# Two-layer transformer trunk with windowed and latent attention, gates and per-layer embeddings

A Trainium2 kernel in Tile, and a series of changes to it. Each change is traced through the code, then its result is given.

The kernel runs a sliding-window attention layer (`phase_a1`, `phase_a2`) and a dense latent-attention layer (`phase_b1`, `phase_b2`, `Dense`), each closed by a `Post` phase that gates, projects, normalises and adds. Most matrix products run on TensorE as three passes over a high and a low `F32R` part; ScalarE and VectorE empty PSUM, GpSimd takes some subtractions, and DMAs pass results between phases through DRAM scratch such as `a_o` and `b_o`. SBUF is `ident` and four large blocks, `R`, `X`, `Y` and `F`, in which `k.at` and `Ring` hand out fixed spots, and PSUM is eight banks handed out by `Banks`. In the attention phases a `Plan` sorts steps by a time number and calls them in that order. Tile then keeps accesses to the same bytes in that program order, so a spot is safe when its last reader is called before its next writer.

## The inputs

The reference program's inputs, by name, type and shape:

~~~text
x: float32 [1, 2048, 1024]
p: float32 [2, 1, 2048, 256]
norm_g: float32 [2, 1024]
a_w_in: float32 [1, 1024, 2560]
a_sink: float32 [1, 16]
a_w_out: float32 [1, 1024, 1024]
b_w_in: float32 [1, 1024, 1696]
b_q_norm: float32 [1, 384]
b_w_qb: float32 [1, 384, 1536]
b_kv_norm: float32 [1, 256]
b_w_kvb: float32 [1, 256, 2048]
b_w_out: float32 [1, 1024, 1024]
ple_w: float32 [2, 256, 1024]
ple_norm_g: float32 [2, 1024]
ple_w_gate: float32 [2, 1024, 1024]
final_norm_g: float32 [1024]
~~~

## The kernel

This version passes the check below. Parts that the changes do not touch are left out, as marked.

~~~python
import math
import concourse.bass as bass
import concourse.tile as tile
from concourse import mybir
from concourse._compat import with_exitstack
F32 = mybir.dt.float32
F32R = mybir.dt.float32r
AF = mybir.ActivationFunctionType
ALU = mybir.AluOpType
AX = mybir.AxisListType
ET = mybir.EngineType
ENGINES = {ET.PE, ET.Activation, ET.DVE, ET.Pool}
PSUM = bass.MemoryType.PSUM
DRAM = bass.MemoryType.DRAM
P = 128
D = 1024
T = 2048
NT = T // P
NC8 = D // P
TG = 512
NG = T // TG
HEADS = 16
EPS = 1e-6
W3 = 384
SCALE_A = 64 ** -0.5
SCALE_B = 96 ** -0.5
BLOCKS = {"R": (128, F32R), "X": (16, F32R), "Y": (16, F32R), "F": (47, F32)}
MAXAT, EXPAT, EXPBY, DENAT_A, TURNAT, TURNBY, PARTAT, MIXAT, FINAT = 0.1, 4.5, 0.75, 0.5, 8.7, 1.33, 0.1, 3, 2
PLEAT, PLEBY, RESTAT, RESTBY = 0.6, 4, 0.4, 0.8
PT, PO_LOAD, PO_GZBY, PO_GATE, PO_GBY, PO_GZ, PO_CUT, PO_RES = 21.8, -30, 2.25, -22, 1.5, 1.5, -12.5, -12
PO_F1, PO_ADD, PO_NORM, PO_TURN, PO_PLE, PO_B0, PO_SIG, PO_STORE = 6.1, 5.3, 12, 27.05, 27, 33.1, 5.3, 46
WA = [(-22, 2.8, 38, "pool"), (-19, 2.8, 38, "pool")] + [
    (-14 + 1.5 * c, 2.8, 38 if c % 2 else 4, "pool") for c in range(6)
]
GA = [(1, 2.7, 38, "act_pool"), (4, 2.7, 22, "act_dve"), (4, 4, 38, "act_pool"), (8.5, 3.7, 22, "act_dve")] + [
    (12.6, 2.7, 30, "act_pool"), (12.8, 2.9, 34, "act_dve"), (12.9, 4, 22, "act_pool"), (15.6, 3, 30, "act_dve")
]
PA_AT, PA_G, PA_1, PA_Z1 = 3, 8.5, -2, 1.6
PA_0 = (-13.5, -4.4, -1.5, -1, -1.2, 1, 1.5, 2.5, -0.3)
WB = [(-160 + 18 * c, 8, (42, 4)[c % 2], "act_dve" if c % 2 else "act_pool") for c in range(8)]
GB = [(-24, 8, 38, "act_dve"), (-14, 8, 38, "act_dve")] + [
    (1 + 2 * c, 2.8, (22, 42)[c % 2], "act_dve" if c % 2 else "act_pool") for c in range(5)
] + [(13, 2.8, 42, "act_dve")]
PB_AT, PB_G = 4, 1
VLAG, ACCAT, DENAT, RECIPAT = 3, 3.4, 8.4, 14.4
KAT = (5, 13)
def fv(ap):
    return ap.bitcast(F32)
class Ring:
    def __init__(self, k, *spots):
        self.k, self.spots, self.n = k, spots, 0
    def tile(self, shape, dtype=F32):
        self.n += 1
        return self.k.at(self.spots[(self.n - 1) % len(self.spots)], shape, dtype)
class Banks:
    def __init__(self, k, lo, hi):
        self.k, self.lo, self.hi, self.n = k, lo, hi, lo
    def next(self):
        b = self.n
        self.n = self.lo + (b + 1 - self.lo) % (self.hi - self.lo)
        return self.k.ps[:, b, :]
class Small:
    def __init__(self, k, lo, hi):
        self.k, self.at, self.hi, self.rings = k, lo, hi, {}
    def tile(self, key, n=1):
        if key not in self.rings:
            self.rings[key] = Ring(self.k, *(("F", self.at + i * n / 256) for i in range(4)))
            self.at += n / 64
            assert self.at <= self.hi
        return self.rings[key].tile([P, n])
class Plan:
    def __init__(self, k):
        self.k, self.steps = k, []
    def add(self, t, f, *args):
        self.steps.append((t, f, args))
    def run(self):
        with self.k.tc.manual_schedule(engines=ENGINES):
            for _, f, args in sorted(self.steps, key=lambda e: e[0]):
                f(*args)
class K:
    def __init__(self, nc, tc, a, ctx):
        self.nc, self.tc, self.a = nc, tc, a
        self.pool = ctx.enter_context(tc.tile_pool(name="sb", bufs=1, reuse_waits="tile"))
        self.ident = self.pool.tile([P, P], F32, name="ident")
        self.blocks = {}
        for n, (kb, dt) in BLOCKS.items():
            self.block(n, dt)
        nc.sync.dma_start(self.ident, a["c_ident"])
        pp = ctx.enter_context(tc.tile_pool(name="banks", bufs=1, space=PSUM))
        self.ps = pp.tile([P, 8, 512], F32, name="ps")
        self.small = Small(self, 46, 47)
        dr = ctx.enter_context(tc.tile_pool(name="scratch", bufs=1, space=DRAM))
        mk = lambda n, s: dr.tile(s, F32, name=n)
        self.a_qs = mk("a_qs", [HEADS, P, T])
        self.a_kh = mk("a_kh", [4, 64, T])
        self.a_kl = mk("a_kl", [4, 64, T])
        self.a_v = mk("a_v", [T, 4, 2, 64])
        self.a_z = mk("a_z", [D, T])
        self.a_o = mk("a_o", [D, T])
        self.ple = [mk("ple0", [T, D]), mk("ple1", [T, D])]
        self.h1 = mk("h1", [T, D])
        self.b_c = mk("b_c", [2, 2, P, T])
        self.b_kr = mk("b_kr", [2, 32, T])
        self.b_z = mk("b_z", [D, T])
        self.b_q = mk("b_q", [HEADS, 2, 64, T])
        self.b_qr = mk("b_qr", [2, 4, P, T])
        self.b_v = mk("b_v", [HEADS, T, 2, 64])
        self.b_o = mk("b_o", [D, T])
        self.a_rden = mk("a_rden", [HEADS, T])
        self.b_den = mk("b_den", [HEADS, T])
        self.b_rden = mk("b_rden", [HEADS, T])
    def block(self, n, dt):
        self.blocks[n] = self.pool.tile([P, BLOCKS[n][0] * 256], dt, name="blk" + n, tag="blk" + n)
    def at(self, spot, shape, dtype=F32):
        n, kb = spot
        lo, size = int(kb * 256), math.prod(shape[1:])
        assert lo + size <= BLOCKS[n][0] * 256, spot
        b = self.blocks[n]
        v = b[0 : shape[0], lo : lo + size]
        if dtype != b.dtype:
            v = v.bitcast(dtype)
        if len(shape) > 2:
            d = " ".join(f"d{i}" for i in range(len(shape) - 1))
            v = v.rearrange(f"p ({d}) -> p {d}", **{f"d{i}": s for i, s in enumerate(shape[1:])})
        return v
    def ring(self, *spots):
        return Ring(self, *spots)
    def fring(self, *kbs):
        return Ring(self, *(("F", kb) for kb in kbs))
    def banks(self, lo, hi):
        return Banks(self, lo, hi)
    def split_sbuf(self, src, hi, lo, pool_lo=True):
        nc = self.nc
        nc.scalar.copy(hi, src)
        eng = nc.gpsimd if pool_lo else nc.vector
        eng.tensor_tensor(out=lo, in0=src, in1=fv(hi), op=ALU.subtract)
    def split_psum(self, src, hi, lo):
        nc = self.nc
        nc.scalar.copy(hi, src)
        nc.vector.tensor_tensor(out=lo, in0=src, in1=fv(hi), op=ALU.subtract)
    def rstd(self, src, n, junk, key):
        nc = self.nc
        ss = self.small.tile("ss" + key)
        nc.scalar.activation(junk, src, AF.Square, accum_out=ss)
        v = self.small.tile("v" + key)
        nc.vector.tensor_scalar(out=v, in0=ss, scalar1=1.0 / n, scalar2=EPS, op0=ALU.mult, op1=ALU.add)
        r = self.small.tile("r" + key)
        nc.scalar.activation(r, v, AF.Sqrt)
        nc.vector.reciprocal(r, r)
        w = self.small.tile("w" + key)
# ... lines 151 to 153 left out
        return r
    def norm_to(self, dst, src, n, g, key):
        r = self.rstd(src, n, dst, key)
        self.nc.vector.scalar_tensor_tensor(
            out=dst, in0=src, scalar=r, in1=g, op0=ALU.mult, op1=ALU.mult
        )
    def transposed(self, psp, src, hi, lo):
        nc = self.nc
        for half in range(2):
# ... lines 163 to 168 left out
    def mm3(self, out, pairs, first=True, last=True):
        mm = self.nc.tensor.matmul
        n = len(pairs)
        for i, ((lh, ll), (rh, rl)) in enumerate(pairs):
            mm(out, lhsT=lh, rhs=rh, start=(first and i == 0), stop=False)
            mm(out, lhsT=lh, rhs=rl, start=False, stop=False)
            mm(out, lhsT=ll, rhs=rh, start=False, stop=(last and i == n - 1))
    def bcast_load(self, dst, row):
        self.nc.sync.dma_start(dst, row.unsqueeze(0).broadcast_to([P, row.shape[0]]))
def phase_a1(k):
# ... lines 179 to 186 left out
    def tiles(tg):
        for i in range(4):
            xt = xts.tile([P, D])
# ... lines 190 to 192 left out
            xg = xgs.tile([P, D])
# ... lines 194 to 196 left out
    def weights(ch, blk):
        wh = k.at((blk, 0), [P, NC8, 256], F32R)
        wl = k.at((blk, 8), [P, NC8, 256], F32R)
        src = w_in[:, ch * 256 : (ch + 1) * 256].rearrange("(c p) n -> p c n", p=P)
        for half in range(2):
            s = slice(4 * half, 4 * half + 4)
            wf = stage.tile([P, 4, 256])
            nc.sync.dma_start(wf, src[:, s, :])
            k.split_sbuf(wf, wh[:, s, :], wl[:, s, :])
        return wh, wl
    def product(w, s, tg, ps, cs=range(NC8)):
        wh, wl = w
        sl = slice(s * P, (s + 1) * P)
        k.mm3(ps, [((wh[:, c, sl], wl[:, c, sl]), (uh[tg][:, c, :], ul[tg][:, c, :])) for c in cs], cs[0] == 0, cs[-1] == NC8 - 1)
    def hilo(ps, dst_hi, dst_lo):
        h = ehs.tile([P, TG], F32R)
        l = els.tile([P, TG], F32R)
        k.split_psum(ps, h, l)
        for i in range(2):
            nc.scalar.dma_start(dst_hi[i], fv(h[64 * i : 64 * i + 64, :]))
            nc.scalar.dma_start(dst_lo[i], fv(l[64 * i : 64 * i + 64, :]))
    def keys(w, s, tg):
        tok = slice(tg * TG, (tg + 1) * TG)
        ps = mps.next()
        product(w, s, tg, ps)
        hilo(ps, [k.a_kh[2 * s + i, :, tok] for i in range(2)], [k.a_kl[2 * s + i, :, tok] for i in range(2)])
    def values(w, t):
# ... lines 224 to 227 left out
        vt = vts.tile([P, 4, 2, 64], F32R)
        k.split_psum(ps[:, :256].rearrange("p (g d) -> p g d", g=4), vt[:, :, 0, :], vt[:, :, 1, :])
        nc.scalar.dma_start(k.a_v[t * P : (t + 1) * P], fv(vt))
    def queries(w, ch, s, tg):
        tok = slice(tg * TG, (tg + 1) * TG)
        h0 = 2 * (2 * ch + s)
        ps = mps.next()
        product(w, s, tg, ps)
        hilo(ps, [k.a_qs[h0 + i, 0:64, tok] for i in range(2)], [k.a_qs[h0 + i, 64:128, tok] for i in range(2)])
    def gates(ps, ch, s, tg):
        r0 = (2 * ch + s) * P
        zt = zts.tile([P, TG])
        nc.scalar.activation(zt, ps, AF.Silu)
        nc.scalar.dma_start(k.a_z[r0 : r0 + P, tg * TG : (tg + 1) * TG], zt)
# ... lines 242 to 270 left out
    for s in range(2):
        ps = last.next()
        for cs in (range(0, 3), range(3, 6), range(6, 8)):
            rest.append((product, w, s, NG - 1, ps, cs))
        rest.append((gates, ps, 3, s, NG - 1))
    return rest
def phase_a2(k, rest, post):
    nc, a = k.nc, k.a
    sets = [[k.at(("R", kb), sh, F32R) for kb, sh in zip(kbs, ([P, 4, 4 * P], [64, 4, 4 * P], [P, 4, 4, P]))]
            for kbs in ((0, 8, 16), (96, 104, 112))]
    qas = Ring(k, ("R", 64), ("R", 120))
    pwh, pwl = [k.at(("R", kb), [P, 2, 2, D], F32R) for kb in (24, 40)]
    phs, pls = k.ring(("R", 56), ("R", 58)), k.ring(("R", 60), ("R", 62))
    pbh, pbl = k.ring(*(("R", 72 + 2 * i) for i in range(6))), k.ring(*(("R", 84 + 2 * i) for i in range(6)))
    bias = {}
    plos, pts, t1s = k.fring(0, 4), k.fring(38, 40), k.fring(32, 34, 36)
    lgs_ = k.fring(*(8 + 1.5 * i for i in range(16)))
    rel = k.at(("F", 42), [P, W3])
    rss = k.fring(44, 44.5)
    small = Small(k, 45, 46)
    sink, sink_s = small.tile("sink", HEADS), small.tile("sink_s", HEADS)
    s_ps, t_ps, o_ps, p_ps = k.banks(0, 3), k.banks(3, 5), k.banks(5, 7), k.banks(7, 8)
    def setup():
        nc.sync.dma_start(rel, a["c_rel"])
        k.bcast_load(sink, a["a_sink"][0])
        nc.vector.tensor_scalar_mul(sink_s, sink, 1.0 / SCALE_A)
    def make_bias(blk, heads):
        k.block(blk, F32)
        for i, h in enumerate(heads):
            bias[h] = k.at((blk, 1.5 * i), [P, W3])
            nc.gpsimd.tensor_scalar_mul(bias[h], rel, -(2.0 ** (-8.0 * (h + 1) / HEADS)) / SCALE_A)
    def load_keys(b):
        k0, k1 = max(b - 1, 0), min(b + 3, NT)
        n = k1 - k0
        tok = slice(k0 * P, k1 * P)
# ... lines 306 to 311 left out
    def ple_weight(i, c):
        pw = plos.tile([P, D])
        nc.sync.dma_start(pw, a["ple_w"][i][c * P : (c + 1) * P, :])
        k.split_sbuf(pw, pwh[:, i, c, :], pwl[:, i, c, :])
    pst = {}
    def ple_load(t):
        tok = slice(t * P, (t + 1) * P)
        pt = pts.tile([P, 2, 2, P])
        for i in range(2):
            nc.sync.dma_start(pt[:, i], a["c_pT"][i][:, tok].rearrange("(c p) t -> p c t", p=P))
        pst[t] = pt
    def ple_split(t):
        ph, pl = phs.tile([P, 2, 2, P], F32R), pls.tile([P, 2, 2, P], F32R)
        nc.gpsimd.tensor_copy(ph, pst[t])
        nc.gpsimd.tensor_tensor(out=pl, in0=pst[t], in1=fv(ph), op=ALU.subtract)
        pst[t] = (ph, pl)
    def ple_half(t, i, hf):
        ph, pl = pst[t]
        if hf == 0:
            pst["o"] = plos.tile([P, D])
        ot = pst["o"]
        sl = slice(hf * 512, (hf + 1) * 512)
        ps = p_ps.next()
        k.mm3(ps, [((ph[:, i, c, :], pl[:, i, c, :]), (pwh[:, i, c, sl], pwl[:, i, c, sl])) for c in range(2)])
        nc.scalar.copy(ot[:, sl], ps)
        if hf:
            nc.sync.dma_start(k.ple[i][t * P : (t + 1) * P], ot)
    bst = {}
    def prep(b):
        k0, k1 = max(b - 1, 0), min(b + 2, NT)
        nk = k1 - k0
        c0 = (k0 - (b - 1)) * P
        w = nk * P
        if b % 2 == 0:
            bst[-1] = load_keys(b)
        base, kk, kl, vv = bst[-1]
        keys = slice((k0 - base) * P, (k1 - base) * P)
        qa = qas.tile([P, HEADS, P], F32R)
        nc.sync.dma_start(fv(qa), k.a_qs[:, :, b * P : (b + 1) * P].rearrange("h p t -> p h t"))
        bst[b] = (qa, small.tile("rd", HEADS), kk, kl, vv, k0 - base, nk, c0, w, keys)
    groups = [(b, g) for b in range(NT) for g in range(4)]
    gst = {}
    def score(n, j):
# ... lines 355 to 361 left out
    def maxes(n, j):
        b, g = groups[n]
        c0, w = bst[b][7:9]
        if j == 0:
            gst[n] = ([], small.tile("mx", 4))
        lgs, mx = gst[n]
        h = 4 * g + j
        sp = gst.pop((n, "s", j))
        lg = lgs_.tile([P, W3])
        nc.vector.tensor_tensor_reduce(
            out=lg[:, :w], in0=sp[:, :w], in1=bias[h][:, c0 : c0 + w], scale=1.0,
            scalar=sink_s[:, h : h + 1], op0=ALU.add, op1=ALU.max, accum_out=mx[:, j : j + 1],
        )
        lgs.append(lg)
        if j == 3:
            nm, es = small.tile("nm", 4), small.tile("es", 4)
            nc.vector.tensor_scalar_mul(nm, mx, -SCALE_A)
            nc.vector.tensor_tensor(out=es, in0=sink[:, 4 * g : 4 * g + 4], in1=nm, op=ALU.add)
            gst[n] = (lgs, nm, es, small.tile("den", 4))
# ... lines 381 to 389 left out
    def denom(n):
        b, g = groups[n]
        lgs, nm, es, den = gst[n]
        rd = bst[b][1][:, 4 * g : 4 * g + 4]
        nc.vector.tensor_tensor(out=rd, in0=den, in1=es, op=ALU.add)
        nc.vector.reciprocal(rd, rd)
    def turn(n, i):
        lgs = gst[n][0]
        tp = t_ps.next()
        for j in range(4):
            nc.tensor.transpose(tp[:, j * P : (j + 1) * P], lgs[j][:, i * P : (i + 1) * P], k.ident)
        gst[n, i] = (tp, pbh.tile([P, 512], F32R), pbl.tile([P, 512], F32R))
    def part(n, i):
        k.split_psum(*gst[n, i])
    def mix(n, i):
        b, g = groups[n]
        vv, kb, nk = bst[b][4:7]
        if i == 0:
            gst[n, "o"] = o_ps.next()
        op = gst[n, "o"]
        _, ph, pl = gst.pop((n, i))
        v = vv[:, kb + i, g, :]
        nc.tensor.matmul(op, lhsT=v, rhs=ph, start=(i == 0), stop=False)
        nc.tensor.matmul(op, lhsT=v, rhs=pl, start=False, stop=(i == nk - 1))
    def finish(n):
        b, g = groups[n]
        rdb = bst[b][1]
        tok = slice(b * P, (b + 1) * P)
        op = gst.pop((n, "o"))
        t1 = t1s.tile([64, 512])
        nc.scalar.copy(t1, op[64:128, :])
        nc.vector.tensor_tensor(out=t1, in0=op[0:64, :], in1=t1, op=ALU.add)
        nc.sync.dma_start(
            k.a_o[256 * g : 256 * g + 256, tok].rearrange("(h d) t -> d h t", d=64),
            t1.rearrange("d (h t) -> d h t", h=4),
        )
        if g == 3:
            rp = t_ps.next()
            nc.tensor.transpose(rp[:HEADS, :P], rdb, k.ident)
            rs = rss.tile([HEADS, P])
            nc.scalar.copy(rs, rp[:HEADS, :P])
            nc.sync.dma_start(k.a_rden[:, tok], rs)
    setup()
    prep(0)
# ... lines 434 to 462 left out
class Post:
    def __init__(self, k, layer, wo, wg, sets, o_dram, rden, z_dram, w_out, resid, out, final):
        self.k, self.layer, self.final = k, layer, final
        self.o_dram, self.rden, self.z_dram, self.resid, self.out = o_dram, rden, z_dram, resid, out
        self.srcs = (w_out, k.a["ple_w_gate"][layer])
        self.spots = (wo, wg)
        self.ohs, self.ols = k.ring(*(s[0] for s in sets)), k.ring(*(s[1] for s in sets))
        self.ofs, self.gzs, self.xrs = k.fring(0, 4), k.fring(8, 10, 12), k.fring(14, 18, 22)
        self.hgs, self.plts = k.fring(26, 30), k.fring(34)
        self.tps, self.mps = k.banks(0, 2), k.banks(2, 8)
        self.w = [[None] * NC8, [None] * NC8]
        self.st = {}
    def gammas(self):
        k = self.k
        self.g = k.at(("F", 38), [P, D])
        k.bcast_load(self.g, k.a["ple_norm_g"][self.layer])
    def last_gamma(self):
        self.gf = self.k.at(("F", 42), [P, D])
        self.k.bcast_load(self.gf, self.k.a["final_norm_g"])
    def stage(self, n, c, spot):
        k = self.k
        wf = k.at(spot, [P, D])
        k.nc.sync.dma_start(wf, self.srcs[n][c * P : (c + 1) * P, :])
        self.st[n, c] = wf
# ... lines 487 to 496 left out
    def load(self, t):
        k, nc = self.k, self.k.nc
        tok = slice(t * P, (t + 1) * P)
        of = self.ofs.tile([P, NC8, P])
        nc.sync.dma_start(of, self.o_dram[:, tok].rearrange("(c p) t -> p c t", p=P))
        self.st["of", t] = of
    def load_gate(self, t, c):
        k, nc = self.k, self.k.nc
        tok = slice(t * P, (t + 1) * P)
        rt, zt = self.gzs.tile([P, 4, P]), self.gzs.tile([P, 4, P])
# ... lines 507 to 511 left out
    def gate(self, t, c, n):
        nc = self.k.nc
        o4 = self.st["of", t][:, c : c + 4, :]
        x = self.st["gz", t, c][n]
        eng = nc.gpsimd if n else nc.vector
        eng.tensor_tensor(out=o4, in0=o4, in1=x, op=ALU.mult)
    def cut(self, t):
        of = self.st.pop(("of", t))
        oh, ol = self.ohs.tile([P, NC8, P], F32R), self.ols.tile([P, NC8, P], F32R)
        self.k.split_sbuf(of, oh, ol)
        self.st["o", t] = (oh, ol)
    def load_resid(self, t):
        xr = self.xrs.tile([P, D])
        self.k.nc.sync.dma_start(xr, self.resid[t * P : (t + 1) * P])
        self.st["xr", t] = xr
    def mm(self, n, src, hf):
        sl = slice(hf * 512, (hf + 1) * 512)
        ps = self.mps.next()
        h, l = src
        self.k.mm3(ps, [((h[:, c, :], l[:, c, :]), (self.w[n][c][0][:, sl], self.w[n][c][1][:, sl])) for c in range(NC8)])
        return ps, sl
    def front(self, t, hf):
        self.st["f", t, hf] = self.mm(0, self.st["o", t], hf)
    def add(self, t, hf):
        ps, sl = self.st.pop(("f", t, hf))
        xr = self.st["xr", t]
        self.k.nc.vector.tensor_tensor(out=xr[:, sl], in0=ps, in1=xr[:, sl], op=ALU.add)
    def norm(self, t):
        hg = self.hgs.tile([P, D])
        self.k.norm_to(hg, self.st["xr", t], D, self.g, "p")
        self.st["hg", t] = hg
    def turn(self, t):
        hh, hl = self.ohs.tile([P, NC8, P], F32R), self.ols.tile([P, NC8, P], F32R)
        self.k.transposed(self.tps, self.st["hg", t], hh, hl)
        self.st["h", t] = (hh, hl)
    def load_ple(self, t):
        pt = self.plts.tile([P, D])
        self.k.nc.sync.dma_start(pt, self.k.ple[self.layer][t * P : (t + 1) * P])
        self.st["pt", t] = pt
    def back(self, t, hf):
        ps, sl = self.mm(1, self.st["h", t], hf)
        self.st["b", t, hf] = ps, sl
    def mixin(self, t, hf):
        nc = self.k.nc
        ps, sl = self.st.pop(("b", t, hf))
# ... lines 557 to 560 left out
        eng.tensor_tensor(out=xr[:, sl], in0=xr[:, sl], in1=pt[:, sl], op=ALU.add)
    def store(self, t):
        k, nc = self.k, self.k.nc
        tok = slice(t * P, (t + 1) * P)
        xr, pt = self.st.pop(("xr", t)), self.st.pop(("pt", t))
        if self.final:
            k.norm_to(pt, xr, D, self.gf, "f")
            nc.scalar.dma_start(self.out[tok], pt)
        else:
            nc.scalar.dma_start(self.out[tok], xr)
    def schedule(self, plan, at, unit, first, floor):
        for t in range(NT):
            t0 = at + PT * t * unit
            add = lambda dt, f, *args: plan.add(t0 + dt * unit, f, t, *args)
            if t == 0 and first:
                tl, t1, t2, t3, t4, t5, t6, t7, t8 = first
                for x, f, args in (
                    (tl, self.load, ()), (t1, self.load_gate, (0,)), (t2, self.gate, (0, 0)), (t3, self.gate, (0, 1)),
                    (t4, self.load_gate, (4,)), (t5, self.gate, (4, 0)), (t6, self.gate, (4, 1)), (t7, self.cut, ()),
                    (t8, self.load_resid, ()),
                ):
                    plan.add(x, f, t, *args)
            else:
                plan.add(max(t0 + PO_LOAD * unit, floor.get(t, 0)), self.load, t)
                for c in (0, 4):
                    plan.add(max(t0 + (PO_LOAD + PO_GZBY * c) * unit, floor.get((t, c), 0)), self.load_gate, t, c)
                    for n in range(2):
                        add(PO_GATE + PO_GBY * c + PO_GZ * n, self.gate, c, n)
                add(PO_CUT, self.cut)
                add(PO_RES, self.load_resid)
            for hf in range(2):
                add(0.1 + PO_F1 * hf, self.front, hf)
                add(0.1 + PO_F1 * hf + PO_ADD, self.add, hf)
                add(PO_B0 + 5.2 * hf, self.back, hf)
                add(PO_B0 + 5.2 * hf + PO_SIG, self.mixin, hf)
            add(PO_NORM, self.norm)
            add(PO_TURN, self.turn)
            add(PO_PLE, self.load_ple)
            add(PO_STORE, self.store)
    def renew(self):
        self.k.block("X", F32R)
        self.k.block("Y", F32R)
    def weights(self, plan, base, n, table):
        for c, (t, dt, kb, how) in enumerate(table):
            plan.add(base + t, self.stage, n, c, ("F", kb))
            plan.add(base + t + dt, self.split, n, c, how)
    def enter_a(self, plan, end):
        self.weights(plan, end, 0, WA)
        self.weights(plan, end, 1, GA)
        plan.add(end + 1, self.renew)
        plan.add(end + PA_G, self.gammas)
        self.schedule(plan, end + PA_AT, 1 / 1.3, [end + x for x in PA_0], {1: end + PA_1, (1, 0): end + PA_Z1})
    def enter_b(self, plan):
        end = NT * NG * HEADS
        self.weights(plan, end, 0, WB)
        self.weights(plan, end, 1, GB)
        plan.add(end + PB_G, self.gammas)
        plan.add(end + PB_AT + 20, self.last_gamma)
        self.schedule(plan, end + PB_AT, 1 / 1.3, None, {})
def phase_b1(k):
    nc, a = k.nc, k.a
    NW = 672
    stage, xts, xgs, cfs = k.fring(0, 4), k.fring(8, 18), k.fring(42), k.fring(29, 32)
    uhs, uls = k.ring(("Y", 0), ("R", 64)), k.ring(("Y", 4), ("R", 68))
    ehs, els = k.ring(("Y", 8), ("Y", 10)), k.ring(("Y", 12), ("Y", 14))
# ... lines 626 to 639 left out
    def up(t):
        xt = xts.tile([P, D])
        nc.sync.dma_start(xt, k.h1[t * P : (t + 1) * P])
        xg = xgs.tile([P, D])
        k.norm_to(xg, xt, D, g, "b")
        us[t] = uhs.tile([P, NC8, P], F32R), uls.tile([P, NC8, P], F32R)
        k.transposed(tps, xg, *us[t])
    def cut(src, dsts, pool_lo=True):
        wf = stage.tile([P, D])
        n = src.shape[-1]
        nc.sync.dma_start(wf[:, :n], src)
        k.split_sbuf(wf[:, :n], *dsts, pool_lo=pool_lo)
    def weights():
        for c in range(NC8):
            cut(a["b_w_in"][0][c * P : (c + 1) * P, 0:NW], wc[c], c % 2 == 0)
# ... lines 655 to 661 left out
    def down(t):
        uh, ul = us.pop(t)
        lt = slice(t % 4 * P, t % 4 * P + P)
        cf = cfs.tile([P, NW])
# ... lines 666 to 674 left out
        t1, t2 = k.small.tile("t1", 16), k.small.tile("t2", 16)
# ... lines 676 to 696 left out
    def v_rope(t):
        tok = slice(t * P, (t + 1) * P)
        lt = slice(t % 4 * P, t % 4 * P + P)
        for hf in range(2):
            vt = vts.tile([P, 8, 2, 64], F32R)
# ... lines 702 to 725 left out
        rh, rl = rhs.tile([P, 512], F32R), rls.tile([P, 512], F32R)
# ... lines 727 to 731 left out
    def nope(tg):
# ... lines 733 to 735 left out
        for hp in range(8):
# ... lines 737 to 739 left out
            eh, el = ehs.tile([P, TG], F32R), els.tile([P, TG], F32R)
# ... lines 741 to 751 left out
    for tg in range(NG):
        for i in range(5):
            t = 4 * tg + i
            if i < 4:
                down(t)
                if t + 2 < NT:
                    up(t + 2)
            if i > 0:
                v_rope(t - 1)
        nope(tg)
def phase_b2(k, extra):
    nc, a = k.nc, k.a
    GT = 256
    stage, xts, xgs = k.fring(0, 4), k.fring(8, 18), k.fring(42)
    zts = k.fring(26, 28, 30, 32)
    uhs, uls = k.ring(("Y", 0), ("X", 0)), k.ring(("R", 64), ("X", 8))
    w = [[k.at(("R", kb), [P, NC8, 256], F32R) for kb in kbs] for kbs in ((0, 8), (16, 24), (32, 72), (80, 112))]
    tps, mps = k.banks(0, 2), k.banks(2, 6)
    def weights():
        for j in range(4):
            src = a["b_w_in"][0][:, 672 + 256 * j : 928 + 256 * j].rearrange("(c p) n -> p c n", p=P)
            for half in range(2):
                s = slice(4 * half, 4 * half + 4)
                wf = stage.tile([P, 4, 256])
                nc.sync.dma_start(wf, src[:, s, :])
                k.split_sbuf(wf, w[j][0][:, s, :], w[j][1][:, s, :], pool_lo=(half == 0))
    def up(tg):
        uh, ul = uhs.tile([P, NC8, GT], F32R), uls.tile([P, NC8, GT], F32R)
        for i in range(GT // P):
            xt = xts.tile([P, D])
            nc.sync.dma_start(xt, k.h1[tg * GT + i * P : tg * GT + (i + 1) * P])
            xg = xgs.tile([P, D])
            k.norm_to(xg, xt, D, k.g_b, "z")
            lt = slice(i * P, (i + 1) * P)
            k.transposed(tps, xg, uh[:, :, lt], ul[:, :, lt])
        return uh, ul
    cur = up(0)
    weights()
    for tg in range(T // GT):
        nxt = up(tg + 1) if tg + 1 < T // GT else None
        uh, ul = cur
        for j in range(4):
            ps = mps.next()
            for e in range(2):
                sl = slice(e * P, (e + 1) * P)
                k.mm3(
                    ps[:, e * GT : (e + 1) * GT],
                    [((w[j][0][:, c, sl], w[j][1][:, c, sl]), (uh[:, c, :], ul[:, c, :])) for c in range(NC8)],
                )
            zt = zts.tile([P, 2, GT])
            nc.scalar.activation(zt, ps.rearrange("p (e t) -> p e t", e=2), AF.Silu)
            nc.scalar.dma_start(
                k.b_z[2 * j * P : (2 * j + 2) * P, tg * GT : (tg + 1) * GT].rearrange("(e p) t -> p e t", e=2), zt
            )
            for f in extra.get((tg, j), ()):
                f()
        cur = nxt
class Dense:
    def __init__(self, k):
        self.k = k
        at = lambda n, kb, sh: k.at((n, kb), sh, F32R)
        self.ch, self.cl = at("R", 40, [P, 2, T]), at("R", 88, [P, 2, T])
        self.wh, self.wl = at("R", 56, [P, 2, D]), at("R", 104, [P, 2, D])
        self.kh = [at("R", 120, [97, T]), at("R", 64, [97, T]), at("R", 32, [97, T])]
        self.kl = [at("Y", 8, [96, T]), at("Y", 0, [96, T]), at("R", 72, [96, T])]
        self.vt = [at("R", 16, [P, NT, P]), at("R", 24, [P, NT, P])]
        self.qhs, self.qls = k.ring(("R", 0), ("R", 2), ("R", 4)), k.ring(("R", 6), ("R", 8), ("R", 10))
        self.ah, self.al = at("R", 12, [P, TG]), at("R", 14, [P, TG])
        self.on = at("R", 112, [P, P])
        self.phs = k.ring(*(("X", 2 * i) for i in range(6)), ("R", 114))
        self.pls = k.ring(("X", 12), ("X", 14), *(("R", 80 + 2 * i) for i in range(4)), ("R", 116))
        self.stages = k.fring(12)
        self.ehs, self.els = k.fring(36, 38), k.fring(40, 14)
        self.small, self.mts = Small(k, 34, 36), k.fring(16, 16.5)
        self.pes, self.accs = k.fring(18, 20, 22), k.fring(24, 26)
        self.ots, self.drs = k.fring(28, 30), k.fring(32)
        self.s_ps, self.o_ps, self.m_ps = k.banks(0, 4), k.banks(4, 6), k.banks(6, 8)
        self.units = [(h, g) for h in range(HEADS) for g in range(NG)]
        self.state, self.acts = {}, {}
    def latents(self):
        k, nc = self.k, self.k.nc
        for s, ct in ((0, self.ch), (1, self.cl)):
            nc.sync.dma_start(fv(ct), k.b_c[s].rearrange("c p t -> p c t"))
    def weights(self):
        k, nc = self.k, self.k.nc
        for c, f in [(c, slice(512 * n, 512 * n + 512)) for c in range(2) for n in range(2)]:
            wf = self.stages.tile([P, 512])
            nc.sync.dma_start(wf, k.a["c_wk"][c * P : (c + 1) * P, f])
            k.split_sbuf(wf, self.wh[:, c, f], self.wl[:, c, f], pool_lo=False)
    def rope_rows(self, i):
        k, nc = self.k, self.k.nc
        nc.sync.dma_start(fv(self.kh[i][64:96, :]), k.b_kr[0])
        nc.sync.dma_start(fv(self.kl[i][64:96, :]), k.b_kr[1])
        nc.gpsimd.memset(fv(self.kh[i][96:97, :]), 1.0)
    def make_k(self, hp, tg):
        k, nc = self.k, self.k.nc
        sl = slice(hp * P, (hp + 1) * P)
        tok = slice(tg * TG, (tg + 1) * TG)
        ps = self.m_ps.next()
        k.mm3(ps, [((self.wh[:, c, sl], self.wl[:, c, sl]), (self.ch[:, c, tok], self.cl[:, c, tok])) for c in range(2)])
        eh, el = self.ehs.tile([P, TG], F32R), self.els.tile([P, TG], F32R)
        k.split_psum(ps, eh, el)
        for i in range(2):
            n = (2 * hp + i) % 3
            nc.sync.dma_start(fv(self.kh[n][0:64, tok]), fv(eh[64 * i : 64 * i + 64, :]))
            nc.sync.dma_start(fv(self.kl[n][0:64, tok]), fv(el[64 * i : 64 * i + 64, :]))
    def load_v(self, h):
        k = self.k
        k.nc.sync.dma_start(fv(self.vt[h % 2]), k.b_v[h].rearrange("(n p) s d -> p n (s d)", p=P))
    def load_q(self, u):
        k, nc = self.k, self.k.nc
        h, g = self.units[u]
        tok = slice(g * TG, (g + 1) * TG)
        qh, ql = self.qhs.tile([97, TG], F32R), self.qls.tile([96, TG], F32R)
        r0 = 32 * (h % 4)
        for s, q in ((0, qh), (1, ql)):
            nc.sync.dma_start(fv(q[0:64, :]), k.b_q[h, s][:, tok])
            nc.sync.dma_start(fv(q[64:96, :]), k.b_qr[s, h // 4, r0 : r0 + 32, tok])
        self.state[u] = (qh, ql, self.small.tile("mm", 16).rearrange("p (a b) -> p a b", a=4))
    def max_step(self, u, s):
        nc = self.k.nc
        h, g = self.units[u]
        qh, ql, mm = self.state[u]
        qt, kc = s // 4, s % 4
        ps = self.m_ps.next()
        nc.tensor.matmul(
            ps, lhsT=qh[0:96, qt * P : (qt + 1) * P], rhs=self.kh[h % 3][0:96, kc * TG : (kc + 1) * TG],
            start=True, stop=True,
        )
        nc.vector.tensor_reduce(out=mm[:, qt, kc : kc + 1], in_=ps, axis=AX.X, op=ALU.max)
    def max_fold(self, u):
        qh, ql, mm = self.state[u]
        m = self.small.tile("m", 4)
        self.k.nc.vector.tensor_reduce(out=m, in_=mm, axis=AX.X, op=ALU.max)
        self.state[u] = (qh, ql, m)
    def max_row(self, u):
        nc = self.k.nc
        qh, ql, m = self.state[u]
        ps = self.m_ps.next()
        nc.tensor.transpose(ps[0:4, 0:P], m, self.k.ident)
        mt = self.mts.tile([4, P], F32R)
        nc.scalar.mul(mt, ps[0:4, 0:P], -1.0)
        nc.sync.dma_start(fv(qh[96:97, :]), fv(mt))
    def scores(self, u, kt):
        nc = self.k.nc
        h, g = self.units[u]
        qh, ql, _ = self.state[u]
        kh, kl = self.kh[h % 3], self.kl[h % 3]
        kt_ = slice(kt * P, (kt + 1) * P)
        sp = self.s_ps.next()
        nc.tensor.matmul(sp, lhsT=kl[:, kt_], rhs=qh[0:96, :], start=True, stop=False)
        nc.tensor.matmul(sp, lhsT=kh[0:96, kt_], rhs=ql, start=False, stop=False)
        nc.tensor.matmul(sp, lhsT=kh[:, kt_], rhs=qh, start=False, stop=True)
        ph, pl, pe = self.phs.tile([P, TG], F32R), self.pls.tile([P, TG], F32R), self.pes.tile([P, TG])
        nc.scalar.activation(pe, sp, AF.Exp, scale=SCALE_B)
        nc.scalar.copy(ph, pe)
        self.acts.setdefault(u, {})[kt] = (pe, ph, pl)
    def lows(self, u, kt):
        nc = self.k.nc
        st = self.acts[u]
        pe, ph, pl = st[kt]
        nc.vector.tensor_tensor(out=pl, in0=pe, in1=fv(ph), op=ALU.subtract)
        if kt == 1:
            st["acc"] = self.accs.tile([P, TG])
        if kt > 0:
            prev = st[0][0] if kt == 1 else st["acc"]
            nc.gpsimd.tensor_tensor(out=st["acc"], in0=prev, in1=pe, op=ALU.add)
    def values(self, u, kt):
        nc = self.k.nc
        h, g = self.units[u]
        st = self.acts[u]
        if kt == 0:
            st["o"] = self.o_ps.next()
        _, ph, pl = st[kt]
        v = self.vt[h % 2][:, kt, :]
        nc.tensor.matmul(st["o"], lhsT=v, rhs=ph, start=(kt == 0), stop=False)
        nc.tensor.matmul(st["o"], lhsT=v, rhs=pl, start=False, stop=(kt == NT - 1))
    def evacuate(self, u):
        k, nc = self.k, self.k.nc
        h, g = self.units[u]
        o = self.acts[u]["o"]
        t = self.ots.tile([64, TG])
        nc.scalar.copy(t, o[64:128, :])
        nc.vector.tensor_tensor(out=t, in0=o[0:64, :], in1=t, op=ALU.add)
        nc.sync.dma_start(k.b_o[64 * h : 64 * h + 64, g * TG : (g + 1) * TG], t)
    def split_acc(self, u):
        self.k.split_sbuf(self.acts[u]["acc"], self.ah, self.al)
    def density(self, u):
        k, nc = self.k, self.k.nc
        h, g = self.units[u]
        self.acts.pop(u)
        ps = self.m_ps.next()
        for n, x in enumerate((self.ah, self.al)):
            nc.tensor.matmul(ps, lhsT=self.on, rhs=x, start=(n == 0), stop=(n == 1))
        dr = self.drs.tile([1, TG])
        nc.scalar.copy(dr, ps[0:1, :])
        tok = slice(g * TG, (g + 1) * TG)
        nc.sync.dma_start(k.b_den[h : h + 1, tok], dr)
        dd = self.small.tile("dd", 16)[0:32, :]
        nc.sync.dma_start(dd, k.b_den[h, tok].rearrange("(p f) -> p f", p=32))
        self.state["d", u] = dd
    def recip(self, u):
        k, nc = self.k, self.k.nc
        h, g = self.units[u]
        dd = self.state.pop(("d", u))
        nc.vector.reciprocal(dd, dd)
        nc.sync.dma_start(k.b_rden[h, g * TG : (g + 1) * TG].rearrange("(p f) -> p f", p=32), dd)
    def start(self):
        def load():
            self.latents()
            self.weights()
            self.rope_rows(0)
        def keys():
            self.rope_rows(1)
            for tg in range(NG):
                self.make_k(0, tg)
        def queries():
            self.load_q(0)
            self.load_q(1)
        def maxes():
            self.load_v(0)
            for s in range(16):
                self.max_step(0, s)
            self.max_fold(0)
            self.max_row(0)
            for s in range(8):
                self.max_step(1, s)
        def rest():
            self.rope_rows(2)
            self.k.nc.gpsimd.memset(fv(self.on), 1.0)
        return {(4, 3): (load,), (6, 3): (keys,), (7, 0): (queries,), (7, 1): (maxes,), (7, 3): (rest,)}
    def schedule(self, plan):
        nu = len(self.units)
        for u, (h, g) in enumerate(self.units):
            t0 = NT * u
            if u + 2 < nu:
                plan.add(t0, self.load_q, u + 2)
            if h + 1 < HEADS and g == 1:
                plan.add(t0, self.load_v, h + 1)
            for kt in range(NT):
                t = t0 + kt
                plan.add(t, self.scores, u, kt)
                v, s = (u + 1, kt + 8) if kt < 8 else (u + 2, kt - 8)
                if v < nu:
                    plan.add(t + 0.1, self.max_step, v, s)
                plan.add(t + 0.2, self.lows, u, kt)
                plan.add(t + VLAG, self.values, u, kt)
            plan.add(t0 + NT - 1 + VLAG + 0.1, self.evacuate, u)
            plan.add(t0 + NT + ACCAT, self.split_acc, u)
            plan.add(t0 + NT + DENAT, self.density, u)
            plan.add(t0 + NT + RECIPAT, self.recip, u)
            if h % 2 == 1 and h + 1 < HEADS and g < 2:
                for i in range(2):
                    plan.add(t0 + KAT[i] + 0.5, self.make_k, (h + 1) // 2, 2 * g + i)
            if u + 1 < nu:
                plan.add(t0 + 7.6, self.max_fold, u + 1)
                plan.add(t0 + 9.6, self.max_row, u + 1)
@with_exitstack
def trunk(ctx, tc: tile.TileContext, a: dict, out):
    k = K(tc.nc, tc, a, ctx)
    rest = phase_a1(k)
    wo = [("R", 4 * i) for i in range(16)]
    wg = [("X", 0), ("X", 4), ("Y", 8), ("Y", 12)] + [("R", kb) for kb in (120, 124, 96, 100, 104, 108, 112, 116, 72, 76, 80, 84)]
    sets = [(("R", 64), ("R", 68)), (("X", 8), ("X", 12)), (("Y", 0), ("Y", 4))]
    post = Post(k, 0, wo, wg, sets, k.a_o, k.a_rden, k.a_z, a["a_w_out"][0], a["x"][0], k.h1, False)
    phase_a2(k, rest, post)
    phase_b1(k)
    dense = Dense(k)
    phase_b2(k, dense.start())
    wo = [("R", 40 + 4 * i) for i in range(8)] + [("R", 88 + 4 * i) for i in range(6)] + [("Y", 0), ("Y", 4)]
    wg = [("R", kb) for kb in (32, 36, 72, 76, 0, 4, 120, 124, 24, 28, 80, 84, 8, 116, 12, 112)]
    sets = [(("R", 16), ("R", 20)), (("X", 8), ("X", 12)), (("Y", 8), ("Y", 12))]
    post = Post(k, 1, wo, wg, sets, k.b_o, k.b_rden, k.b_z, a["b_w_out"][0], k.h1, out[0], True)
    plan = Plan(k)
    dense.schedule(plan)
    post.enter_b(plan)
    plan.run()
def host_arrays(inputs):
    import numpy as np
    arr = {n: np.ascontiguousarray(v) for n, v in inputs.items()}
    p = arr.pop("p")
    wq = arr.pop("b_w_qb")[0].reshape(384, HEADS, 96)
    wkv = arr.pop("b_w_kvb")[0].reshape(256, HEADS, 128)
    arr["c_pT"] = np.ascontiguousarray(p[:, 0].transpose(0, 2, 1))
    arr["c_wq"] = np.concatenate([wq[:, :, :64].reshape(384, 1024), wq[:, :, 64:].reshape(384, 512)], axis=1)
# ... lines 1037 to 1046 left out
def kernel(**inputs):
# ... lines 1048 to 1053 left out
    for n, v in arr.items():
        arrays[f"in_{n}"] = v
        aps[n] = nc.dram_tensor(f"in_{n}", v.shape, mybir.dt.from_np(v.dtype), kind="ExternalInput").ap()
    out = nc.dram_tensor("out_0", (1, T, D), F32, kind="ExternalOutput").ap()
# ... lines 1058 to 1062 left out
~~~

## The check

Each version is built for the chip and then run in the instruction-level simulator with its race detector on. The run must end, and the outputs must be finite and agree with the reference within bounds. A version can fail by a data race (a PSUM bank conflict among them), a semaphore race, a deadlock, NaN or inf, wrong values, a read of memory that it has not written, or a refusal by the build. The simulator fills memory that was never written with NaN and refuses most reads of bytes that still belong to an earlier tile. Tile gives a tile its slot at its first write; tiles of one tag take their slots in the order in which the code first writes them, while other ready work may be reordered; a deadlock over slots is found when the kernel is built.

## Change 1, to the kernel above

~~~diff
--- before.py
+++ after.py
@@ -42,8 +42,9 @@
     (1 + 2 * c, 2.8, (22, 42)[c % 2], "act_dve" if c % 2 else "act_pool") for c in range(5)
 ] + [(13, 2.8, 42, "act_dve")]
 PB_AT, PB_G = 4, 1
-VLAG, ACCAT, DENAT, RECIPAT = 3, 3.4, 8.4, 14.4
-KAT = (5, 13)
+VLAG, ACCAT, DENAT, RECIPAT = 3.3, 5.4, 8.4, 13.4
+KAT = (6, 12)
+MXAT, LOWAT, EVAT, FOLDAT, ROWAT = 0.25, 0.3, 0.5, 8.4, 9.6
 def fv(ap):
     return ap.bitcast(F32)
 class Ring:
~~~

The change retunes `VLAG`, `ACCAT`, `RECIPAT` and `KAT`, and defines five more timing constants that no printed line uses. Two things are to be checked: whether `split_acc` still runs after the last `lows` of its unit and before `density` pops `self.acts[u]`, and whether `make_k` fills each `kh` and `kl` after their old head's last read and before the new head's first `max_step`.

With `t0 = NT * u`, the last `lows` of a unit is at `t0` + 15.2, `evacuate` at `t0` + 18.4, `split_acc` at `t0` + 21.4, and `density`, which pops `self.acts[u]`, at `t0` + 24.4. `recip` follows at `t0` + 29.4. `accs` has two spots, so unit u+2 first writes this `acc` at `t0` + 33.2. Unit 63's `acc` at `F` 26 is split at 1029.4; `Post.norm(0)` takes `F` 26 at 1037.2. `values` reads `ph` and `pl` 3.3 after `scores`, and both rings have seven spots, reused after 7. The sum is complete when split, and still there.

For odd `h`, `make_k` runs at 64h + 6.5, 12.5, 22.5 and 28.5, for heads h+1 and h+2. Their slots modulo 3 held heads h-2 and h-1, whose last `scores` is at 64h - 1. Head h+1's first `max_step` is planned from unit 4h+2 at `kt` 8, at 64h + 40.1, and head h+2's at 64h + 104.1. All four token groups land between the old reads and the new ones.

Verdict: it passes the check.

Result: the version passed the check.

## Change 2, to the kernel above

~~~diff
--- before.py
+++ after.py
@@ -334,8 +334,9 @@
         ps = p_ps.next()
         k.mm3(ps, [((ph[:, i, c, :], pl[:, i, c, :]), (pwh[:, i, c, sl], pwl[:, i, c, sl])) for c in range(2)])
         nc.scalar.copy(ot[:, sl], ps)
-        if hf:
-            nc.sync.dma_start(k.ple[i][t * P : (t + 1) * P], ot)
+        pst["o", t, i] = ot
+    def ple_store(t, i):
+        nc.sync.dma_start(k.ple[i][t * P : (t + 1) * P], pst.pop(("o", t, i)))
     bst = {}
     def prep(b):
         k0, k1 = max(b - 1, 0), min(b + 2, NT)
@@ -414,11 +415,21 @@
     def finish(n):
         b, g = groups[n]
         rdb = bst[b][1]
-        tok = slice(b * P, (b + 1) * P)
         op = gst.pop((n, "o"))
         t1 = t1s.tile([64, 512])
         nc.scalar.copy(t1, op[64:128, :])
         nc.vector.tensor_tensor(out=t1, in0=op[0:64, :], in1=t1, op=ALU.add)
+        rs = None
+        if g == 3:
+            rp = t_ps.next()
+            nc.tensor.transpose(rp[:HEADS, :P], rdb, k.ident)
+            rs = rss.tile([HEADS, P])
+            nc.scalar.copy(rs, rp[:HEADS, :P])
+        gst[n, "t"] = (t1, rs)
+    def store(n):
+        b, g = groups[n]
+        tok = slice(b * P, (b + 1) * P)
+        t1, rs = gst.pop((n, "t"))
         nc.sync.dma_start(
             k.a_o[256 * g : 256 * g + 256, tok].rearrange("(h d) t -> d h t", d=64),
             t1.rearrange("d (h t) -> d h t", h=4),
~~~

The change takes the output DMAs out of `ple_half` and `finish` and puts them in new functions `ple_store` and `store`. Two things are to be checked: whether `phase_a2`'s plan runs `ple_store` and `store` for every tile and group before `Post` reads `k.ple`, `a_o` and `a_rden`, and whether `ot`, `t1` and `rs` keep their `plos`, `t1s` and `rss` spots until those DMAs read them.

`finish` keeps the copy, the add and, for `g == 3`, the transpose into `rs`, then ends at `gst[n, "t"] = (t1, rs)`. `ple_half` ends at `pst["o", t, i] = ot`. The DMAs into `k.a_o` and `k.ple` are now bodies of `store` and `ple_store`. The kernel above has neither name in `phase_a2`, so lines the diff leaves alone cannot plan them, and the added lines are definitions without a `plan.add`. All 64 groups finish, and their tiles stay in the dictionaries.

`plos` has two spots, `t1s` three and `rss` two, so `t1` of group n is overwritten by group n+3. No DMA reads any of them first; the spots are handed on with their contents lost. A second fault lies in `store`: the kept lines under `if g == 3:` still name `rdb`, which `finish` defines and `store` does not. It is not met, since `store` is never called.

`Post.load(0)` is planned at `end` - 13.5 and reads `self.o_dram[:, tok]`, which is `k.a_o`. Nothing has written that scratch tensor, so the simulator delivers NaN.

Verdict: it produces NaN or inf.

Result: the version produced NaN or inf.

~~~text
NonfiniteError: a_o_75 has 131072 nan elements, 100%
~~~

## Change 3, to the kernel above

~~~diff
--- before.py
+++ after.py
@@ -583,7 +583,7 @@
             else:
                 plan.add(max(t0 + PO_LOAD * unit, floor.get(t, 0)), self.load, t)
                 for c in (0, 4):
-                    plan.add(max(t0 + (PO_LOAD + PO_GZBY * c) * unit, floor.get((t, c), 0)), self.load_gate, t, c)
+                    add(PO_LOAD + PO_GZBY * c, self.load_gate, c)
                     for n in range(2):
                         add(PO_GATE + PO_GBY * c + PO_GZ * n, self.gate, c, n)
                 add(PO_CUT, self.cut)
@@ -609,7 +609,7 @@
         self.weights(plan, end, 1, GA)
         plan.add(end + 1, self.renew)
         plan.add(end + PA_G, self.gammas)
-        self.schedule(plan, end + PA_AT, 1 / 1.3, [end + x for x in PA_0], {1: end + PA_1, (1, 0): end + PA_Z1})
+        self.schedule(plan, end + PA_AT, 1 / 1.3, [end + x for x in PA_0], {1: end + PA_1})
     def enter_b(self, plan):
         end = NT * NG * HEADS
         self.weights(plan, end, 0, WB)
~~~

The change drops the floor on `load_gate` times in `Post.schedule`, so that tile 1's first gate load runs at its computed time instead of `PA_Z1`. Two things are to be checked: whether every `rt` and `zt` in `gzs` is read by its `gate` before the ring hands out that spot again, and whether the `lgs_` tiles under those `F` spots have had their last read by then.

`gzs` has three spots, `F` 8, 10 and 12, and each `load_gate` takes two. Tile 0's calls come from `PA_0`: `load_gate(0, 0)` at `end` - 4.4 takes `F` 8 and 10; its gates read at -1.5 and -1; `load_gate(0, 4)` is at -1.2. For tile 1, `t0` is `end` + 3 + 21.8/1.3 = `end` + 19.77, so `load_gate(1, 0)` now falls at 19.77 - 30/1.3 = `end` - 3.31, where `PA_Z1` had held it at +1.6. It is the ring's second caller and takes `F` 12 and 8.

`F` 8 is thus refilled with tile 1's data at -3.31, before either gate of tile 0 has read it. `load_gate(0, 4)` then takes `F` 10 and 12 at -1.2: it destroys tile 0's second operand before the gate at -1, and tile 1's first, due at +2.85 or later.

`F` 8–14 lies over `lgs_` spots 0 to 3, which last hold the four tiles of group 60. Each `turn` reads all four together, and the kernel above already overwrites three at `end` - 4.4, so they are finished. The gates still multiply `of` by another tile's operand: finite, wrong products reach `k.h1`.

Verdict: it gives wrong values.

Result: the version gave wrong values.

~~~text
output 0 (1, 2048, 1024): relative error 6.605e-01 (under 2e-2 is asked for); farthest at (0, 36, 634): 2.261653423309326 for -3.5722296237945557
~~~
